# Projection phase: chunk-0 activations interleaved with the weight pieces in one opening sequence, tensor engine chunk loop unrolled

A Trainium2 kernel in raw Bass, reviewed for correctness before it was run.

## The reference

~~~python
import math
import jax, jax.numpy as jnp
from jax import lax
import numpy as np
D_MODEL = 1024
BATCH = 1
SEQ = 2048
DEPTH = 1
DEC_BATCH = 8
DEC_SEQ = 16
PAST_LEN = 512
CHUNK = 64
QBLOCK = 128
N_HEADS = 8
QK_NOPE = 64
QK_ROPE = 32
V_DIM = 64
Q_LORA = 256
KV_LORA = 256
ROPE_THETA = 10000.0
MLA_WIDTH = N_HEADS * V_DIM
ATTN_SCALE = 1.0 / math.sqrt(QK_NOPE + QK_ROPE)
POOL_WINDOWS = (2, 4, 8, 16)
N_POOL_GROUPS = 4
POOL_WIDTH = D_MODEL - MLA_WIDTH
POOL_GROUP_W = POOL_WIDTH // N_POOL_GROUPS
POOL_HIST = max(POOL_WINDOWS) - 1
IN_WIDTH = Q_LORA + KV_LORA + QK_ROPE + POOL_WIDTH
D_FF = 2816
CONV_W = 3
PLE_DIM = 256
ALPHA = (2 * DEPTH) ** 0.25
BETA = (8 * DEPTH) ** -0.25
LN_EPS = 1e-5
RMS_EPS = 1e-6
NEG = -1e30
kernel_name = "mla_pool_convffn_deepnorm_stream_step"
def rms_norm(x, g):
    xf = x.astype(jnp.float32)
    y = xf * lax.rsqrt(jnp.mean(xf * xf, axis=-1, keepdims=True) + RMS_EPS)
    return (y * g.astype(jnp.float32)).astype(x.dtype)
def layer_norm(x, g, b):
    xf = x.astype(jnp.float32)
    mu = jnp.mean(xf, axis=-1, keepdims=True)
    var = jnp.mean(jnp.square(xf - mu), axis=-1, keepdims=True)
    y = (xf - mu) * lax.rsqrt(var + LN_EPS)
    return (y * g.astype(jnp.float32) + b.astype(jnp.float32)).astype(x.dtype)
def rope_tables(pos):
    inv = 1.0 / (ROPE_THETA ** (jnp.arange(0, QK_ROPE, 2, dtype=jnp.float32) / QK_ROPE))
    ang = pos.astype(jnp.float32)[:, None] * inv[None, :]
    return jnp.cos(ang), jnp.sin(ang)
def apply_rope(x, cos, sin):
    half = x.shape[-1] // 2
    x1, x2 = x[..., :half], x[..., half:]
    c, s = cos.astype(x.dtype), sin.astype(x.dtype)
    return jnp.concatenate([x1 * c - x2 * s, x2 * c + x1 * s], axis=-1)
def prompt_attention(q, k, v, pos):
    B, S, H, Dk = q.shape
    nb = S // QBLOCK
    qb = q.reshape(B, nb, QBLOCK, H, Dk).transpose(1, 0, 2, 3, 4)
    k_chunk = pos // CHUNK
    q_chunk = (pos // CHUNK).reshape(nb, QBLOCK)
    def one_block(args):
        qi, qc = args
        s = jnp.einsum('bqhd,bkhd->bhqk', qi, k).astype(jnp.float32) * ATTN_SCALE
        mask = k_chunk[None, :] <= qc[:, None]
        s = jnp.where(mask[None, None], s, NEG)
        p = jax.nn.softmax(s, axis=-1).astype(v.dtype)
        return jnp.einsum('bhqk,bkhd->bqhd', p, v)
    o = lax.map(one_block, (qb, q_chunk))
    return o.transpose(1, 0, 2, 3, 4).reshape(B, S, H, V_DIM)
def sample_attention(q_nope, q_rope, c_all, kr_all, w_kv_b, q_pos):
    L = c_all.shape[1]
    w = w_kv_b.reshape(KV_LORA, N_HEADS, QK_NOPE + V_DIM)
    w_uk, w_uv = w[..., :QK_NOPE], w[..., QK_NOPE:]
    q_lat = jnp.einsum('bqhn,lhn->bqhl', q_nope, w_uk)
    s = (jnp.einsum('bqhl,bkl->bhqk', q_lat, c_all)
         + jnp.einsum('bqhr,bkr->bhqk', q_rope, kr_all)).astype(jnp.float32) * ATTN_SCALE
    mask = (jnp.arange(L) // CHUNK)[None, :] <= (q_pos // CHUNK)[:, None]
    s = jnp.where(mask[None, None], s, NEG)
    p = jax.nn.softmax(s, axis=-1).astype(c_all.dtype)
    o_lat = jnp.einsum('bhqk,bkl->bqhl', p, c_all)
    return jnp.einsum('bqhl,lhv->bqhv', o_lat, w_uv)
def pool_mix(u_ext, n_hist, pos0, w_pool, s_pool):
    B, L, _ = u_ext.shape
    T = L - n_hist
    G, C = N_POOL_GROUPS, POOL_GROUP_W
    ug = u_ext.astype(jnp.float32).reshape(B, L, G, C)
    cs = jnp.concatenate([jnp.zeros((B, 1, G, C), jnp.float32), jnp.cumsum(ug, axis=1)], axis=1)
    win = np.array(POOL_WINDOWS, dtype=np.int32)
    j = np.arange(T, dtype=np.int32)[:, None]
    hi = np.broadcast_to(n_hist + j + 1, (T, G))
    lo = np.maximum(hi - win[None, :], 0)
    cnt = np.minimum(win[None, :], pos0 + j + 1).astype(np.float32)
    gi = np.arange(G)[None, :]
    win_sum = cs[:, hi, gi] - cs[:, lo, gi]
    d = win_sum / jnp.asarray(cnt)[None, :, :, None] - ug[:, n_hist:]
    y = jnp.einsum('btgc,gcd->btgd', d.astype(u_ext.dtype), w_pool)
    return y.reshape(B, T, POOL_WIDTH) * s_pool
def conv_ffn(h, conv_hist, w_up, w_dw, b_dw, w_down):
    up = h @ w_up
    T = up.shape[1]
    ext = jnp.concatenate([conv_hist.astype(up.dtype), up], axis=1)
    c = ext[:, 0:T] * w_dw[0] + ext[:, 1:T + 1] * w_dw[1] + ext[:, 2:T + 2] * w_dw[2] + b_dw
    a, b = jnp.split(c, 2, axis=-1)
    return (jax.nn.silu(a) * b) @ w_down, ext[:, -(CONV_W - 1):]
def layer(x, pe, pos0, ckv_hist, kr_hist, pool_hist, conv_hist, lp):
    (w_in, g_q, w_q_b, g_kv, w_kv_b, w_pool, s_pool, w_o, ln1_g, ln1_b,
     w_up, w_dw, b_dw, w_down, w_pg, w_pe, ln2_g, ln2_b) = lp
    B, T, _ = x.shape
    pos = pos0 + jnp.arange(T, dtype=jnp.int32)
    cos, sin = rope_tables(pos)
    z = x @ w_in
    q_a, c_raw, kr_raw, u = jnp.split(z, [Q_LORA, Q_LORA + KV_LORA, Q_LORA + KV_LORA + QK_ROPE], axis=-1)
    q = (rms_norm(q_a, g_q) @ w_q_b).reshape(B, T, N_HEADS, QK_NOPE + QK_ROPE)
    q_nope = q[..., :QK_NOPE]
    q_rope = apply_rope(q[..., QK_NOPE:], cos[:, None, :], sin[:, None, :])
    c = rms_norm(c_raw, g_kv)
    kr = apply_rope(kr_raw, cos, sin)
    if ckv_hist is None:
        kv = (c @ w_kv_b).reshape(B, T, N_HEADS, QK_NOPE + V_DIM)
        k = jnp.concatenate([kv[..., :QK_NOPE],
                             jnp.broadcast_to(kr[:, :, None, :], (B, T, N_HEADS, QK_ROPE))], axis=-1)
        qf = jnp.concatenate([q_nope, q_rope], axis=-1)
        o = prompt_attention(qf, k, kv[..., QK_NOPE:], pos)
        u_ext, n_hist = u, 0
    else:
        c_all = jnp.concatenate([ckv_hist.astype(c.dtype), c], axis=1)
        kr_all = jnp.concatenate([kr_hist.astype(kr.dtype), kr], axis=1)
        o = sample_attention(q_nope, q_rope, c_all, kr_all, w_kv_b, pos)
        u_ext, n_hist = jnp.concatenate([pool_hist.astype(u.dtype), u], axis=1), POOL_HIST
    pool_out = pool_mix(u_ext, n_hist, pos0, w_pool, s_pool)
    new_pool = u_ext[:, -POOL_HIST:]
    mix = jnp.concatenate([o.reshape(B, T, MLA_WIDTH), pool_out], axis=-1) @ w_o
    x1 = layer_norm(ALPHA * x + mix, ln1_g, ln1_b)
    ffn, new_conv = conv_ffn(x1, conv_hist, w_up, w_dw, b_dw, w_down)
    ple = jax.nn.sigmoid(x1 @ w_pg) * (pe @ w_pe)
    x2 = layer_norm(ALPHA * x1 + ffn + ple, ln2_g, ln2_b)
    return x2, c, kr, new_pool, new_conv
def setup_inputs(seed: int = 0) -> dict:
    key = jax.random.key(seed)
    ks = jax.random.split(key, 32)
    f32 = jnp.float32
    nrm = lambda k, shape, std: jax.random.normal(k, shape, f32) * std
    return {
        "x_prompt": nrm(ks[0], (BATCH, SEQ, D_MODEL), 1.0),
        "x_sample": nrm(ks[1], (DEC_BATCH, DEC_SEQ, D_MODEL), 1.0),
        "cache_ckv": nrm(ks[2], (DEPTH, DEC_BATCH, PAST_LEN, KV_LORA), 1.0),
        "cache_krope": nrm(ks[3], (DEPTH, DEC_BATCH, PAST_LEN, QK_ROPE), 1.0),
        "state_pool": nrm(ks[4], (DEPTH, DEC_BATCH, POOL_HIST, POOL_WIDTH), 1.0),
        "state_ffn_conv": nrm(ks[5], (DEPTH, DEC_BATCH, CONV_W - 1, 2 * D_FF), 1.0),
        "p_prompt": nrm(ks[6], (DEPTH, BATCH, SEQ, PLE_DIM), 1.0),
        "p_sample": nrm(ks[7], (DEPTH, DEC_BATCH, DEC_SEQ, PLE_DIM), 1.0),
        "w_in": nrm(ks[8], (DEPTH, D_MODEL, IN_WIDTH), D_MODEL ** -0.5),
        "g_q": 1.0 + nrm(ks[9], (DEPTH, Q_LORA), 0.02),
        "w_q_b": nrm(ks[10], (DEPTH, Q_LORA, N_HEADS * (QK_NOPE + QK_ROPE)), Q_LORA ** -0.5),
        "g_kv": 1.0 + nrm(ks[11], (DEPTH, KV_LORA), 0.02),
        "w_kv_b": nrm(ks[12], (DEPTH, KV_LORA, N_HEADS * (QK_NOPE + V_DIM)), KV_LORA ** -0.5),
        "w_pool": nrm(ks[13], (DEPTH, N_POOL_GROUPS, POOL_GROUP_W, POOL_GROUP_W), POOL_GROUP_W ** -0.5),
        "s_pool": 1.0 + nrm(ks[14], (DEPTH, POOL_WIDTH), 0.02),
        "w_o": nrm(ks[15], (DEPTH, D_MODEL, D_MODEL), BETA * D_MODEL ** -0.5),
        "ln1_g": 1.0 + nrm(ks[16], (DEPTH, D_MODEL), 0.02),
        "ln1_b": nrm(ks[17], (DEPTH, D_MODEL), 0.02),
        "w_up": nrm(ks[18], (DEPTH, D_MODEL, 2 * D_FF), D_MODEL ** -0.5),
        "w_dw": nrm(ks[19], (DEPTH, CONV_W, 2 * D_FF), CONV_W ** -0.5),
        "b_dw": nrm(ks[20], (DEPTH, 2 * D_FF), 0.02),
        "w_down": nrm(ks[21], (DEPTH, D_FF, D_MODEL), BETA * D_FF ** -0.5),
        "w_pg": nrm(ks[22], (DEPTH, D_MODEL, D_MODEL), D_MODEL ** -0.5),
        "w_pe": nrm(ks[23], (DEPTH, PLE_DIM, D_MODEL), BETA * PLE_DIM ** -0.5),
        "ln2_g": 1.0 + nrm(ks[24], (DEPTH, D_MODEL), 0.02),
        "ln2_b": nrm(ks[25], (DEPTH, D_MODEL), 0.02),
    }
def reference(x_prompt, x_sample, cache_ckv, cache_krope, state_pool, state_ffn_conv, p_prompt, p_sample,
              w_in, g_q, w_q_b, g_kv, w_kv_b, w_pool, s_pool, w_o, ln1_g, ln1_b,
              w_up, w_dw, b_dw, w_down, w_pg, w_pe, ln2_g, ln2_b):
    n_past = cache_ckv.shape[2]
    hp, hs = x_prompt, x_sample
    ckv_p, kr_p, pool_p, conv_p = [], [], [], []
    ckv_s, kr_s, pool_s, conv_s = [], [], [], []
    for i in range(DEPTH):
        lp = (w_in[i], g_q[i], w_q_b[i], g_kv[i], w_kv_b[i], w_pool[i], s_pool[i], w_o[i],
              ln1_g[i], ln1_b[i], w_up[i], w_dw[i], b_dw[i], w_down[i], w_pg[i], w_pe[i],
              ln2_g[i], ln2_b[i])
        zero_conv = jnp.zeros((hp.shape[0], CONV_W - 1, 2 * D_FF), hp.dtype)
        hp, c1, k1, pl1, cv1 = layer(hp, p_prompt[i], 0, None, None, None, zero_conv, lp)
        hs, c2, k2, pl2, cv2 = layer(hs, p_sample[i], n_past, cache_ckv[i], cache_krope[i],
                                     state_pool[i], state_ffn_conv[i], lp)
        ckv_p.append(c1); kr_p.append(k1); pool_p.append(pl1); conv_p.append(cv1)
        ckv_s.append(c2); kr_s.append(k2); pool_s.append(pl2); conv_s.append(cv2)
    return (hp, hs,
            jnp.stack(ckv_p), jnp.stack(kr_p), jnp.stack(pool_p), jnp.stack(conv_p),
            jnp.stack(ckv_s), jnp.stack(kr_s), jnp.stack(pool_s), jnp.stack(conv_s))
_drawn_inputs = setup_inputs
def setup_inputs(seed=0):
    import zlib
    import numpy as np
    out = dict(_drawn_inputs(seed))
    spreads = {}
    factors = {'cache_krope': 4.322,
     'g_q': 8.0,
     'g_kv': 2.817,
     's_pool': 8.0,
     'ln1_g': 2.822,
     'ln1_b': 2.811,
     'b_dw': 7.138,
     'ln2_g': 2.847,
     'ln2_b': 2.806}
    for name, (base, spread) in spreads.items():
        noise = np.random.default_rng([zlib.crc32(name.encode()), seed]).standard_normal(out[name].shape)
        drawn = base * np.exp(spread * noise) if base else spread * noise
        out[name] = __import__('jax').numpy.asarray(drawn.astype(out[name].dtype))
    for name, factor in factors.items():
        out[name] = (out[name] * factor).astype(out[name].dtype)
    return out
~~~

## The kernel before

This version passed the check below.

Parts that the change does not touch are left out, as marked.

~~~python
from contextlib import ExitStack
import concourse.bass as bass
from concourse import mybir
F32 = mybir.dt.float32
F32R = mybir.dt.float32r
ACT = mybir.ActivationFunctionType
ALU = mybir.AluOpType
AX = mybir.AxisListType
P = 128
D = 1024
KD = D // P
SEQ = 2048
ROWS, NEW, PAST = 8, 16, 512
SAMPLE = ROWS * NEW
TOK = SEQ + SAMPLE
LORA = 256
ROPE = 32
NOPE = 64
VD = 64
HEADS = 8
MLA = HEADS * VD
POOLS = (2, 4, 8, 16)
HIST = 15
FF = 2816
FT = FF // P
PLE = 256
CW = 512
CHUNKS = SEQ // CW
ALPHA = 2.0 ** 0.25
SCALE = (NOPE + ROPE) ** -0.5
NEG = -1e30
ds = bass.ds
class Arena:
    def __init__(self, nc, ctx, tag):
        self.nc, self.ctx, self.tag = nc, ctx, tag
    def sb(self, name, shape, dt=F32):
        return self.ctx.enter_context(self.nc.sbuf_tensor(f"{self.tag}_{name}", shape, dt))
    def bank(self, name):
        return self.ctx.enter_context(self.nc.psum_tensor(f"{self.tag}_{name}", [P, 512], F32))
    def sem(self, name):
        return self.nc.alloc_semaphore(name=f"{self.tag}_{name}")
def take(eng, met):
    eng.sem_inc(met, 1)
def f32(ap):
    return ap.bitcast(F32)
def product(pe, out, pairs, rhs_pairs, first, last, **kw):
    (lh, ll), (rh, rl) = pairs, rhs_pairs
    pe.matmul(out, lh, rh, start=first, stop=False, **kw)
    pe.matmul(out, ll, rh, start=False, stop=False, **kw)
    return pe.matmul(out, lh, rl, start=False, stop=last, **kw)
def at(c, per, k):
    return (c + 2) * per + k + 1
UNITS = ("u3", "u2", "u1", "u0", "c0", "c1", "q0", "q1", "kr")
UNIT_BANK = (0, 1, 2, 3, 0, 1, 2, 3, 0)
NU = len(UNITS)
RAW = 4
W_PIECES = 2 * 8 + 1 + 1
def nth(c, per, k):
    return (c + 1) * per + k + 1
def phase_project(nc, g):
    with ExitStack() as ctx:
        ar = Arena(nc, ctx, "pj")
        sb, bank, sem = ar.sb, ar.bank, ar.sem
        raw = sb("raw", [P, RAW, CW])
        w_hi = sb("w_hi", [P, 8, KD, P], F32R)
        w_lo = sb("w_lo", [P, 8, KD, P], F32R)
        wk_hi = sb("wk_hi", [P, KD, 64], F32R)
        wk_lo = sb("wk_lo", [P, KD, 64], F32R)
        wp_hi = sb("wp_hi", [P, 4, P], F32R)
        wp_lo = sb("wp_lo", [P, 4, P], F32R)
        x_hi = sb("x_hi", [P, 2, KD, CW], F32R)
        x_lo = sb("x_lo", [P, 2, KD, CW], F32R)
        u = sb("u", [P, 4, 16 + CW])
# ... lines 74 to 119 left out
        SAMPLE_C = CHUNKS
        PJ_EPS = 1e-6
# ... lines 122 to 125 left out
            else:
                m = n
                w_dst += [(w_hi[:, m, 4 * h:4 * h + 4, :], w_lo[:, m, 4 * h:4 * h + 4, :]) for h in range(2)]
        w_dst.append((wp_hi[:, :, :], wp_lo[:, :, :]))
        assert len(w_dst) == W_PIECES and W_PIECES % 2 == 0
        def unit_w(n, k):
            if UNITS[n] == "kr":
                return wk_hi[:, k, :], wk_lo[:, k, :]
            m = n
            return w_hi[:, m, k, :], w_lo[:, m, k, :]
        def x_slot(k):
            return (W_PIECES + k) % RAW
        def x_piece(c, k):
            return W_PIECES + c * KD + k
        def x_use(c, k):
            return len(range(x_slot(k), W_PIECES, 2 * RAW)) + k // RAW + 1 + c * (KD // RAW)
        def w_raw(m):
            s = m % (2 * RAW)
            return raw[:, s, :] if s < RAW else lat[:, s - RAW, :]
        def rows16(ap):
            return ap.rearrange("p (r t) -> p r t", t=NEW)
        def rows32(ap):
            return ap.rearrange("p (r t) -> p r t", t=32)
        block = ctx.enter_context(nc.Block())
        @block.sync
        def _(sp):
            sp.dma_start(gains[:, :], g["gains"]).then_inc(const_in, 16)
            sp.dma_start(inv_cnt[:, :, :, :], g["inv_cnt"]).then_inc(const_in, 16)
            for m in range(W_PIECES):
                if m >= 2 * RAW and m % 2:
                    sp.wait_ge(split_odd, (m - 2 * RAW) // 2 + 1)
                elif m >= 2 * RAW:
                    sp.wait_ge(split_lo, m - 2 * RAW + 1)
                sp.dma_start(w_raw(m), g["w_in_p"][m]).then_inc(landed[m % (2 * RAW)], 16)
            for s, n in ((st_lat[0], 2), (st_lat[1], 2), (st_kr, 1), (st_pool[0], 2), (st_pool[1], 2)):
                sp.sem_inc(s, 16 * n)
            def load_x(c, first=False):
                for k in range(KD):
                    if first and k in (1, 3):
                        sp.wait_ge(split_odd, (x_piece(0, k) - RAW) // 2 + 1)
                    sp.wait_ge(split_lo, x_piece(c, k) - RAW + 1)
                    sp.dma_start(raw[:, x_slot(k), :], g["x_t"][k * P:(k + 1) * P, ds(c * CW, CW)])\
                      .then_inc(landed[x_slot(k)], 16)
            def load_trig(c):
                sp.dma_start(trig[:, :], g["trig_k"][:, ds(c * CW, CW)]).then_inc(trig_in, 16)
            def store_pool(c, width):
                for i in range(4):
                    sp.wait_ge(pool_ev, nth(c, 4, i))
                    row = MLA + (3 - i) * P
                    sp.dma_start(g["mix_t"][row:row + P, ds(c * CW, width)], pool_o[:, i % 2, 0:width])\
                      .then_inc(st_pool[i % 2], 16)
            def store(c, width):
                for i in range(4):
                    dst = (g["c_t"], g["qn_t"])[i // 2]
                    sp.wait_ge(normed, nth(c, 4, i))
                    take(sp, met)
                    sp.dma_start(dst[(i % 2) * P:(i % 2 + 1) * P, ds(c * CW, width)], latn[:, i % 2, 0:width])\
                      .then_inc(st_lat[i % 2], 16)
                sp.wait_ge(kr_ready, nth(c, 1, 0))
                sp.dma_start(g["kr_t"][:, ds(c * CW, width)], kr_t[:, 2, 0:width]).then_inc(st_kr, 16)
            load_x(0, first=True)
            load_trig(0)
            with sp.Fori(0, CHUNKS - 1) as c:
                load_x(c + 1)
                store_pool(c, CW)
                sp.wait_ge(kr_mul, nth(c, 2, 1))
                load_trig(c + 1)
                store(c, CW)
            last = CHUNKS - 1
            load_x(SAMPLE_C)
            sp.wait_ge(diff, nth(last, 4, 3))
            sp.dma_start(g["pool_p"], u[:, :, CW + 1:CW + 16]).then_inc(st_hist, 16)
            sp.wait_ge(st_hist, 16)
            for grp in range(4):
                sp.dma_start(rows32(u[:, grp, 0:ROWS * 32])[:, :, 1:16], g["pool_hist"][:, grp]).then_inc(hist_in, 16)
            store_pool(last, CW)
            sp.wait_ge(kr_mul, nth(last, 2, 1))
            load_trig(SAMPLE_C)
# ... lines 204 to 213 left out
        def _(pool):
            pool.sem_inc(tmp_lo, 8)
            def split_x(c, par):
                for k in range(KD):
                    pool.wait_ge(split_hi, x_piece(c, k) + 1)
                    pool.tensor_tensor(x_lo[:, par, k, :], raw[:, x_slot(k), :], f32(x_hi[:, par, k, :]),
                                       ALU.subtract).then_inc(split_lo, 1)
            def tmp(c, i, src, width):
                pool.wait_ge(tmp_hi, nth(c, 8, i))
                pool.tensor_tensor(t_lo[:, i % 4, 0:width], src[:, 0:width], f32(t_hi[:, i % 4, 0:width]),
                                   ALU.subtract).then_inc(tmp_lo, 1)
            def chunk(c, par, width, more=True):
                for i in range(4):
                    tmp(c, i, dif[:, i % 2, :], width)
                if more:
                    split_x(c + 1, 1 - par)
                for i in range(4):
                    tmp(c, 4 + i, sq[:, :], width)
            for m in range(0, W_PIECES, 2):
                hi, lo = w_dst[m]
                pool.wait_ge(split_hi, m + 1)
                pool.tensor_tensor(lo, w_raw(m).rearrange("p (a b) -> p a b", a=hi.shape[1]), f32(hi),
                                   ALU.subtract).then_inc(split_lo, 2)
            split_x(0, 0)
            with pool.Fori(0, CHUNKS // 2) as it:
                chunk(2 * it, 0, CW)
                chunk(2 * it + 1, 1, CW)
            chunk(SAMPLE_C, 0, SAMPLE, more=False)
        @block.scalar
        def _(act):
            for s, n in ((evac, 8), (squared, 4), (tmp_hi, 8), (root, 2), (pool_ev, 4)):
                act.sem_inc(s, n)
            def split_x(c, par):
                for k in range(KD):
                    act.wait_ge(landed[x_slot(k)], 16 * x_use(c, k))
                    if k == 0:
                        act.wait_ge(unit_done, nth(c - 2, NU, NU - 1))
                    act.activation(x_hi[:, par, k, :], raw[:, x_slot(k), :], ACT.Copy).then_inc(split_hi, 1)
            def keep_u(c, i, width, sample):
                act.wait_ge(unit_done, nth(c, NU, i))
# ... lines 254 to 258 left out
                else:
                    act.wait_ge(step, nth(c, 11, 0))
                    act.activation(u[:, 3 - i, 16:16 + width], src, ACT.Copy).then_inc(evac, 1)
            def difference(c, i, width):
                act.wait_ge(diff, nth(c, 4, i))
# ... lines 264 to 274 left out
            def pooled(c, i, width):
                act.wait_ge(tmp_used, nth(c, 8, i))
                act.wait_ge(st_pool[i % 2], nth(c, 2, i // 2 - 1) * 16)
                act.activation(pool_o[:, i % 2, 0:width], ps_pool[i % 2][:, 0:width], ACT.Copy,
                               scale=gains[:, 4 + 3 - i:5 + 3 - i]).then_inc(pool_ev, 1)
            def chunk(c, par, width, sample=False):
                for i in range(4):
                    keep_u(c, i, width, sample)
                    if i > 0:
                        difference(c, i - 1, width)
                difference(c, 3, width)
                if not sample:
                    split_x(c + 1, 1 - par)
                for i in range(4):
                    latent(c, i, width)
                    pooled(c, i, width)
                for i in range(2):
                    act.wait_ge(var_eps, nth(c, 2, i))
                    act.activation(rstd[:, i, 0:width], rstd[:, i, 0:width], ACT.Sqrt).then_inc(root, 1)
            act.wait_ge(const_in, 32)
            for m in range(W_PIECES):
                hi, _ = w_dst[m]
                act.wait_ge(landed[m % (2 * RAW)], 16 * (m // (2 * RAW) + 1))
                act.activation(hi, w_raw(m).rearrange("p (a b) -> p a b", a=hi.shape[1]),
                               ACT.Copy).then_inc(split_hi, 1)
            for k in range(KD):
                act.wait_ge(landed[x_slot(k)], 16 * x_use(0, k))
                act.activation(x_hi[:, 0, k, :], raw[:, x_slot(k), :], ACT.Copy).then_inc(split_hi, 1)
            with act.Fori(0, CHUNKS // 2) as it:
                chunk(2 * it, 0, CW)
                chunk(2 * it + 1, 1, CW)
            chunk(SAMPLE_C, 0, SAMPLE, sample=True)
        @block.vector
        def _(dve):
            dve.memset(u[:, :, :], 0.0).then_inc(cleared, 1)
            dve.memset(f32(ones[:, :]), 1.0).then_inc(cleared, 1)
            for s, n in ((kr_mul, 2), (kr_ready, 1), (var_eps, 2), (rs, 2), (normed, 4), (step, 11), (diff, 4),
                         (fixed, 9)):
                dve.sem_inc(s, n)
            dve.wait_ge(cleared, 2)
            for m in range(1, W_PIECES, 2):
                hi, lo = w_dst[m]
                dve.wait_ge(split_hi, m + 1)
                dve.tensor_tensor(lo, w_raw(m).rearrange("p (a b) -> p a b", a=hi.shape[1]), f32(hi),
                                  ALU.subtract).then_inc(split_odd, 1)
            dve.wait_ge(const_in, 32)
            def normalise(c, j, width):
                dve.wait_ge(tmp_used, nth(c, 8, 4 + 2 * j + 1))
                dve.wait_ge(normed, nth(c - 1, 4, 2 * j + 1))
                dve.tensor_scalar(rstd[:, j, 0:width], ps_stat[j][:, 0:width], 1.0 / LORA, PJ_EPS,
                                  ALU.mult, ALU.add).then_inc(var_eps, 1)
                dve.wait_ge(root, nth(c, 2, j))
                dve.reciprocal(rstd[:, j, 0:width], rstd[:, j, 0:width]).then_inc(rs, 1)
                dve.wait_ge(rs, nth(c, 2, j))
                for i in (2 * j, 2 * j + 1):
                    dve.wait_ge(evac, nth(c, 8, 4 + i))
                    dve.wait_ge(st_lat[i % 2], nth(c, 2, j - 1) * 16)
                    dve.scalar_tensor_tensor(out=latn[:, i % 2, 0:width], in0=lat[:, i, 0:width],
                                             scalar=gains[:, i:i + 1], in1=rstd[:, j, 0:width],
                                             op0=ALU.mult, op1=ALU.mult).then_inc(normed, 1)
            def pool_group(c, i, width, sample, done):
# ... lines 336 to 361 left out
                else:
                    main.then_inc(fixed, 1)
                    dve.tensor_tensor(fix[:, :], src[:, 16:32], inv_cnt[:, 0, grp, :], ALU.mult).then_inc(fixed, 1)
                    dve.wait_ge(fixed, nth(c, 9, 2 * i + 1))
                    dve.tensor_tensor(dif[:, i % 2, 0:16], fix[:, :], u[:, grp, 16:32], ALU.subtract)\
                       .then_inc(diff, 1)
                return done
            def chunk(c, width, sample=False):
                done = 1
                if not sample:
# ... lines 372 to 375 left out
                if not sample:
                    dve.wait_ge(diff, nth(c, 4, 3))
                    dve.tensor_copy(inv_cnt[:, 0, :, :], inv_cnt[:, 1, :, :]).then_inc(fixed, 1)
                    dve.wait_ge(fixed, nth(c, 9, 8))
                dve.wait_ge(unit_done, nth(c, NU, 8))
# ... lines 381 to 387 left out
                dve.wait_ge(kr_mul, nth(c, 2, 1))
                dve.wait_ge(st_kr, nth(c - 1, 1, 0) * 16)
                dve.tensor_tensor(kr_t[:, 2, 0:width], kr_t[:, 0, 0:width], kr_t[:, 1, 0:width], ALU.add)\
                   .then_inc(kr_ready, 1)
                normalise(c, 0, width)
                normalise(c, 1, width)
            with dve.Fori(0, CHUNKS) as c:
                chunk(c, CW)
            dve.sem_inc(step, 1)
            chunk(SAMPLE_C, SAMPLE, sample=True)
        @block.tensor
        def _(pe):
            pe.sem_inc(unit_done, NU)
            pe.sem_inc(tmp_used, 8)
            pe.wait_ge(cleared, 2)
            pe.wait_ge(split_odd, W_PIECES // 2)
            def squares(c, i, width):
                pe.wait_ge(tmp_lo, nth(c, 8, 4 + i))
                if i % 2 == 0:
                    pe.wait_ge(var_eps, nth(c - 1, 2, i // 2))
                out = ps_stat[i // 2][:, 0:width]
                pe.matmul(out, ones[:, :], t_hi[:, i, 0:width], start=i % 2 == 0, stop=False)
                pe.matmul(out, ones[:, :], t_lo[:, i, 0:width], start=False, stop=i % 2 == 1).then_inc(tmp_used, 1)
            def pooling(c, i, width):
                pe.wait_ge(tmp_lo, nth(c, 8, i))
                pe.wait_ge(pool_ev, nth(c, 4, i - 2))
                product(pe, ps_pool[i % 2][:, 0:width], (wp_hi[:, 3 - i, :], wp_lo[:, 3 - i, :]),
                        (t_hi[:, i, 0:width], t_lo[:, i, 0:width]), True, True).then_inc(tmp_used, 1)
            def chunk(c, par, width):
                for n in range(NU):
                    if n in (6, 7):
                        pooling(c, 2 * n - 12, width)
                        pooling(c, 2 * n - 11, width)
                    if n == 8:
                        squares(c, 0, width)
                        squares(c, 1, width)
                    m = 64 if UNITS[n] == "kr" else P
                    b = UNIT_BANK[n]
                    if n == 0:
                        pe.wait_ge(kr_mul, nth(c - 1, 2, 1))
                    elif n < 4:
                        pe.wait_ge(evac, nth(c - 1, 8, 4 + n))
                        pe.wait_ge(squared, nth(c - 1, 4, n))
                    else:
                        pe.wait_ge(evac, nth(c, 8, n - 4))
                    if n == 8:
                        pe.wait_ge(squared, nth(c, 4, 0))
                    for k in range(KD):
                        if n == 0:
                            pe.wait_ge(split_lo, x_piece(c, k) + 1)
                        mm = product(pe, ps[b][0:m, 0:width], unit_w(n, k),
                                     (x_hi[:, par, k, 0:width], x_lo[:, par, k, 0:width]), k == 0, k == KD - 1)
                    mm.then_inc(unit_done, 1)
                squares(c, 2, width)
                squares(c, 3, width)
            with pe.Fori(0, CHUNKS // 2) as it:
                chunk(2 * it, 0, CW)
                chunk(2 * it + 1, 1, CW)
            chunk(SAMPLE_C, 0, SAMPLE)
HD_W = 8
OUT_RING = 4
H_BANKS = 4
ORDER = (0, 8, 1, 9, 2, 10, 3, 11, 4, 12, 5, 13, 6, 14, 7, 15)
UNITS_H = [(CHUNKS, n) for n in range(HEADS)] + [(c, n) for c in range(CHUNKS) for n in ORDER]
Q_UNITS = [i for i, (_, n) in enumerate(UNITS_H) if n < 8]
Q_INDEX = {i: m for m, i in enumerate(Q_UNITS)}
SLOTS = len(UNITS_H) - HEADS
KEYS = PAST + NEW
KT = PAST // P
ROW_PITCH, ROW_BASE, LATENT_AT = 7, 5, 2
SPLIT_AT = (3, 5, 7, 9)
def phase_heads(nc, g):
    assert KEYS // 64 == PAST // 64
    with ExitStack() as ctx:
# ... lines 462 to 536 left out
        LAST_SLOT = ROW_BASE + ROW_PITCH * (ROWS - 1) + 11
        block = ctx.enter_context(nc.Block())
        @block.sync
        def _(sp):
            def load(c, k):
# ... lines 542 to 545 left out
                src = (g["qn_t"], g["c_t"])[k // 2]
                sp.dma_start(raw[:, k, :], src[(k % 2) * P:(k % 2 + 1) * P, c * CW:(c + 1) * CW]).then_inc(landed[k], 16)
            def load_trig(c):
                if c > 0:
                    sp.wait_ge(turned, 2 * (8 * c + 8))
                sp.dma_start(trig[64:128, :], g["trig_k"][:, c * CW:(c + 1) * CW]).then_inc(trig_in, 16)
            def store(i):
# ... lines 553 to 562 left out
                else:
                    dst, src = g["v"][c * CW + (n - 12) * P:c * CW + (n - 11) * P, :], out[:, r, :]
                sp.dma_start(dst, src).then_inc(stored[r], 16)
            def load_keys(r):
                u, new = r % 2, slice(SEQ + r * NEW, SEQ + (r + 1) * NEW)
# ... lines 568 to 587 left out
            for m in range(4):
                sp.dma_start(raw[:, m, :], g["w_hd_p"][m]).then_inc(landed[m], 16)
            for k in range(2):
                sp.dma_start(rot[:, k, 0:SAMPLE], g["qn_t"][k * P:(k + 1) * P, SEQ:TOK]).then_inc(xs_in, 16)
            sp.dma_start(trig_s[64:128, :], g["trig_k"][:, SEQ:TOK]).then_inc(trig_s_in, 16)
            for m in range(4, HD_W):
                sp.dma_start(raw[:, m, :], g["w_hd_p"][m]).then_inc(landed[m], 16)
            load_trig(0)
            for k in range(4):
# ... lines 597 to 626 left out
            for i in range(OUT_RING):
                sp.wait_ge(stored[i], 16 * len([j for j in range(HEADS, len(UNITS_H)) if j % OUT_RING == i]))
            sp.wait_ge(s_stored, 16)
        @block.gpsimd
        def _(pool):
            def split(c, k):
                par, w = (1, SAMPLE) if c == CHUNKS else (c % 2, CW)
                src = rot[:, k, 0:w] if c == CHUNKS else raw[:, k, :]
                pool.wait_ge(xhi, k + 1 if c == CHUNKS else 2 + 4 * c + k + 1)
                pool.tensor_tensor(x_lo[:, par, k, 0:w], src, f32(x_hi[:, par, k, 0:w]), ALU.subtract).then_inc(xlo, 1)
            def key_lows(r):
                u = r % 2
# ... lines 639 to 658 left out
            def weight(m):
                hi, lo = w_dst[m]
                pool.wait_ge(whi, m + 1)
                pool.tensor_tensor(flat(lo), raw[:, m, :], f32(flat(hi)), ALU.subtract).then_inc(wlo_pool, 1)
            weight(0)
            weight(2)
# ... lines 665 to 688 left out
        def _(act):
            def weight(m):
                act.wait_ge(landed[m], 16)
                act.activation(flat(w_dst[m][0]), raw[:, m, :], ACT.Copy).then_inc(whi, 1)
            def split(c, k):
                par, w = (1, SAMPLE) if c == CHUNKS else (c % 2, CW)
# ... lines 695 to 697 left out
                else:
                    act.wait_ge(landed[k], 16 * (c + 2))
                if c in (1, 2, 3):
                    act.wait_ge(done, HEADS + 16 * (c - 1))
                act.activation(x_hi[:, par, k, 0:w], src, ACT.Copy).then_inc(xhi, 1)
            def copy(i):
                _, n = UNITS_H[i]
# ... lines 705 to 813 left out
        def _(dve):
            def weight(m):
                hi, lo = w_dst[m]
                dve.wait_ge(whi, m + 1)
                dve.tensor_tensor(flat(lo), raw[:, m, :], f32(flat(hi)), ALU.subtract).then_inc(wlo_dve, 1)
            def rotate(i):
                n, m, w = UNITS_H[i][1], Q_INDEX[i], width(i)
# ... lines 821 to 1024 left out
QT = SEQ // P
STRIPS = HEADS * CHUNKS
UNITS_A = [(h, c, kt) for h in range(HEADS) for c in range(CHUNKS) for kt in range(4 * c + 4)]
PEAKS = [(h, t, c) for h in range(HEADS) for t in range(QT) for c in range(t // 4 + 1)]
NUA = len(UNITS_A)
HEAD_U = NUA // HEADS
EARLY, LEAD = 10, 22
LAG = 4
S_BANKS, P_RING, H_RING = 3, 4, 6
PIECES = (("k", 0), ("q", 0), ("k", 1), ("q", 1), ("k", 2), ("q", 2), ("v", 0), ("k", 3), ("q", 3))
PIECE_AT = (2, 5, 8, 11, 14, 17, 20, 23, 26)
ROW_AFTER, COPY_AFTER, REC_AFTER, NORM_AFTER = 4, 1, 9, 14
WARM = 12
FINAL = NUA + LAG + NORM_AFTER + 1
NP_ = len(PIECES)
# ... lines 1040 to 1045 left out
LAST_UNIT = [max(i for i, (h, c, _) in enumerate(UNITS_A) if strip(h, c) == s) for s in range(STRIPS)]
LAST_PEAK = [max(n for n, (h, t, _) in enumerate(PEAKS) if strip(h, t // 4) == s) for s in range(STRIPS)]
PEAK_STEP = {n: i for i in range(-EARLY, NUA) for n in peaks_of(i)}
def phase_attend(nc, g):
    with ExitStack() as ctx:
# ... lines 1051 to 1090 left out
        sum_rows, rec_rows_d = g["x1_t"][0:HEADS, :], g["x1_t"][HEADS:2 * HEADS, :]
        def piece(h, s):
            return h * NP_ + s + 1
        def unit_cols(i):
            _, c, kt = UNITS_A[i]
            return max(0, kt - 4 * c) * P, CW
        def peak_width(n):
            _, t, c = PEAKS[n]
            return CW if c < t // 4 else (t % 4 + 1) * P
        def wait_lo(eng, i):
            if i >= 0:
                eng.wait_ge((lo_even, lo_odd)[i % 2], i // 2 + 1)
        def after(s, i, gap):
            return i == LAST_UNIT[s] + LAG + gap
        block = ctx.enter_context(nc.Block())
        @block.sync
        def _(sp):
# ... lines 1108 to 1117 left out
            for c in range(CHUNKS):
# ... lines 1119 to 1122 left out
                if c == 0:
                    sp.dma_start(ident[:, :], g["ident"]).then_inc(const_in, 16)
                if c == 2:
                    sp.dma_start(raw_v[:, :, :], g["v"].rearrange("(t p) n -> p t n", p=P)[:, :, 0:VD]).then_inc(v_in, 16)
            sp.wait_ge(split_lo, piece(0, NP_ - 1))
            load(1)
            for s in range(STRIPS):
# ... lines 1130 to 1141 left out
                if c == 2 and h + 2 < HEADS:
                    sp.wait_ge(split_lo, piece(h + 1, NP_ - 1))
                    load(h + 2)
            store(STRIPS - 1)
# ... lines 1146 to 1157 left out
        def _(pool):
            def split(h, s):
                hi, lo, src = split_ops(h, s)
                pool.wait_ge(split_hi, piece(h, s))
                pool.tensor_tensor(lo, src, f32(hi), ALU.subtract).then_inc(split_lo, 1)
            def normalise(s):
                pool.wait_ge(rec_in, 16 * (s + 1))
# ... lines 1165 to 1184 left out
        def _(act):
# ... lines 1186 to 1189 left out
            def split(h, s):
# ... lines 1191 to 1196 left out
                else:
                    act.wait_ge({"k": k_in, "q": q_in}[kind], h * 16)
                if h >= 2:
                    act.wait_ge(used if PIECES[s][0] == "v" else scored, (h - 1) * HEAD_U)
                act.activation(hi, src, ACT.Copy).then_inc(split_hi, 1)
            def exponentials(i):
                a, b = unit_cols(i)
# ... lines 1204 to 1217 left out
            opening(0)
            act.wait_ge(const_in, 16)
            act.activation(ident_r[:, :], ident[:, :], ACT.Copy).then_inc(ident_hi, 1)
            opening(1)
# ... lines 1222 to 1300 left out
        def _(pe):
# ... lines 1302 to 1306 left out
            def peak(n):
# ... lines 1308 to 1310 left out
                if t % 4 == 0:
                    pe.wait_ge(split_hi, piece(h, max(PIECES.index(("k", c)), PIECES.index(("q", t // 4)))))
                    if h < 2:
                        pe.wait_ge(kr_hi, c + 1 if h == 0 else CHUNKS + 1)
# ... lines 1315 to 1332 left out
            def scores(i):
# ... lines 1334 to 1338 left out
                if kt == 0:
# ... lines 1340 to 1342 left out
                    if h == 1 and c == 0:
                        pe.wait_ge(cleared, 2)
                    pe.wait_ge(split_lo, piece(h, max(PIECES.index(("k", c)), PIECES.index(("q", c)))))
                if i >= S_BANKS:
                    pe.wait_ge(expd, i - S_BANKS + 1)
# ... lines 1348 to 1356 left out
            def values(i):
# ... lines 1358 to 1361 left out
                if kt == 0:
                    pe.wait_ge(split_lo, piece(h, PIECES.index(("v", 0))))
                    if s >= 2:
                        pe.wait_ge(copied, s - 1)
# ... lines 1366 to 1383 left out
TT = TOK // P
LN_EPS = 1e-5
def phase_mix(nc, g):
    with ExitStack() as ctx:
# ... lines 1388 to 1419 left out
        W = [(wo_hi[:, k, :], wo_lo[:, k, :]) for k in range(KD)] + [(we_hi[:, k, :], we_lo[:, k, :]) for k in range(2)] \
            + [(wg_hi[:, k, :], wg_lo[:, k, :]) for k in range(KD)]
        H = (slice(0, 512), slice(512, 1024))
        slot = [n % 4 if n < 10 else 1 + (n - 10) % 3 for n in range(len(W))]
        def wait_piece(eng, n):
            eng.wait_ge(wlo_pool, n // 2 + 1)
            if n > 0:
                eng.wait_ge(wlo_dve, (n + 1) // 2)
        block = ctx.enter_context(nc.Block())
        @block.sync
        def _(sp):
# ... lines 1431 to 1438 left out
            def load_m(t, u):
                sp.dma_start(m_raw[:, u], g["mix_t"].rearrange("(k p) t -> p k t", p=P)[:, :, ds(t * P, P)])\
                  .then_inc(m_in[u], 16)
                sp.dma_start(e_raw[:, u], g["pe_t"].rearrange("(k p) t -> p k t", p=P)[:, :, ds(t * P, P)])\
                  .then_inc(m_in[u], 16)
            def load_x(t, u):
                sp.dma_start(x_raw[:, u, :], g["x"][ds(t * P, P), :]).then_inc(x_in[u], 16)
            def store(t):
# ... lines 1447 to 1452 left out
            for n in range(KD):
                load_w(n)
                if n == 1:
                    load_m(0, 0)
            sp.dma_start(ln_g[:, :], g["ln1_g"]).then_inc(const_in, 16)
            sp.dma_start(ln_b[:, :], g["ln1_b"]).then_inc(const_in, 16)
            sp.dma_start(ident[:, :], g["ident"]).then_inc(const_in, 16)
            load_x(0, 0)
            load_m(1, 1)
            for n in range(KD, len(W)):
                load_w(n)
            sp.wait_ge(split_lo, at(0, 2, 1))
            load_m(2, 0)
            def step(t, u, m, x=True):
# ... lines 1467 to 1469 left out
                if m:
                    sp.wait_ge(split_lo, at(t + 1, 2, 1))
                    load_m(t + 3, 1 - u)
                store(t)
# ... lines 1474 to 1482 left out
        def _(pool):
            for s, n in ((split_lo, 2), (rs, 1), (scaled, 1)):
                pool.sem_inc(s, 2 * n)
            def weight(n):
                hi, lo = W[n]
                pool.wait_ge(whi, n + 1)
                pool.tensor_tensor(lo, work[:, slot[n], :], f32(hi), ALU.subtract).then_inc(wlo_pool, 1)
            def split(t, u):
                for i, (lo, raw, hi) in enumerate(((m_lo[:], m_raw, m_hi[:]), (e_lo[:, u], e_raw, e_hi[:, u]))):
                    pool.wait_ge(split_hi, at(t, 2, i))
                    pool.tensor_tensor(lo, raw[:, u], f32(hi), ALU.subtract).then_inc(split_lo, 1)
            def normalise(t, u, following=None):
                pool.wait_ge(eps, at(t, 1, 0))
# ... lines 1496 to 1502 left out
            for n in range(0, len(W), 2):
# ... lines 1504 to 1506 left out
                if n == 12:
                    split(1, 1)
            pool.wait_ge(const_in, 48)
            pool.wait_ge(powered, 1)
            normalise(0, 0)
# ... lines 1512 to 1517 left out
        def _(act):
# ... lines 1519 to 1523 left out
            def split(t, u, fill):
                act.wait_ge(m_in[u], fill * 32)
                act.wait_ge(mixed, at(t - 1, 1, 0))
                act.activation(m_hi[:], m_raw[:, u], ACT.Copy).then_inc(split_hi, 1)
                act.wait_ge(emb, at(t - 2, 1, 0))
                act.activation(e_hi[:, u], e_raw[:, u], ACT.Copy).then_inc(split_hi, 1)
            def step(t, u, fill=None):
                act.wait_ge(gated, at(t - 1, 1, 0))
# ... lines 1532 to 1544 left out
            for n in range(len(W)):
# ... lines 1546 to 1548 left out
                if n == 13:
                    split(1, 1, 1)
            act.wait_ge(wlo_pool, len(W) // 2)
            act.wait_ge(wlo_dve, len(W) // 2)
            with act.Fori(0, 7) as it:
                step(2 * it, 0, it + 2)
# ... lines 1555 to 1559 left out
        def _(dve):
# ... lines 1561 to 1563 left out
            def weight(n):
                hi, lo = W[n]
                dve.wait_ge(whi, n + 1)
                dve.tensor_tensor(lo, work[:, slot[n], :], f32(hi), ALU.subtract).then_inc(wlo_dve, 1)
            def statistics(t, u, fill):
                dve.wait_ge(mixed, at(t, 1, 0))
# ... lines 1570 to 1609 left out
            for n in range(1, len(W), 2):
                weight(n)
                if n == 13:
                    dve.wait_ge(wlo_pool, 5)
                    statistics(0, 0, 1)
            dve.wait_ge(const_in, 48)
            dve.wait_ge(wlo_pool, len(W) // 2)
            centre(0, 0)
            shift(0, 0)
# ... lines 1619 to 1624 left out
        def _(pe):
            for s, n in ((mixed, 1), (emb, 1), (turned, 2), (gated, 1)):
                pe.sem_inc(s, 2 * n)
            def mix(t, first=False, parts=range(KD)):
                for k in parts:
                    if k == 0:
                        pe.wait_ge(split_lo, at(t, 2, 0))
                        pe.wait_ge(resid, at(t - 1, 2, 1))
                    if first:
# ... lines 1634 to 1637 left out
                    if k == KD - 1:
                        mm.then_inc(mixed, 1)
            def embed(t, u, first=False):
                if first:
                    wait_piece(pe, KD + 1)
                pe.wait_ge(split_lo, at(t, 2, 1))
                pe.wait_ge(prod, at(t - 1, 2, 1))
                for k in range(2):
# ... lines 1646 to 1649 left out
            def turn(t, u):
                pe.wait_ge(shifted, at(t, 1, 0))
                for i in range(2):
# ... lines 1653 to 1656 left out
                    mm.then_inc(turned, 1)
            def gates(t, first=False):
                pe.wait_ge(sig, at(t - 1, 2, 1))
                for k in range(KD):
# ... lines 1661 to 1675 left out
            mix(1)
            pe.wait_ge(const_in, 48)
            turn(0, 0)
            embed(0, 0, True)
# ... lines 1680 to 1687 left out
BLOCKS = (6, 6, 5)
FIRST = (0, 6, 12)
BW = BLOCKS[0] * P
CHW = BW // 2
PAIRS_F = FT // 2
UNITS_F = 3 * FT
RAWS = 3
XRAWS = 4
EVEN, DOWN, ODD = (0, 1), (2, 3), (4, 5)
LAST = PAIRS_F - 1
def phase_ffn(nc, g):
    assert sum(BLOCKS) == TT and UNITS_F % RAWS == 0
    with ExitStack() as ctx:
# ... lines 1701 to 1739 left out
        H = (slice(0, 512), slice(512, 1024))
# ... lines 1741 to 1756 left out
        def _(sp):
            def load_w(b, n, register=None):
                i = n if register is None else n + 6 * register
                sp.wait_ge(wlo, b * UNITS_F + i + 1)
                sp.dma_start(w_raw[:, n % RAWS, :], g["w_ffn_p"][i] if register is None else
                             g["w_ffn_p"].rearrange("n p c -> p n c")[:, ds(i, 1), :]).then_inc(w_in[n % RAWS], 16)
            def load_x(b, pieces=range(KD)):
                w = BLOCKS[b] * P
                for k in pieces:
# ... lines 1766 to 1777 left out
            for b in range(3):
                if b == 0:
# ... lines 1780 to 1783 left out
                    load_w(b, 2)
                    sp.dma_start(taps[:, :, :, :], g["taps"]).then_inc(const_in, 16)
                    sp.dma_start(s_hist[:, :, :, :, :], g["conv_hist"]).then_inc(const_in, 16)
                    load_x(b, range(4, KD))
                else:
# ... lines 1789 to 1814 left out
        def opening_units():
            return (0, ODD[0]), (1, ODD[1]), (2, DOWN[0]), (3, DOWN[1])
        def even_units(first, last):
            own = () if first else ((4, ODD[0]), (5, ODD[1]))
            a = 4 if first else 6
            return own, tuple((a + i, EVEN[i]) for i in range(2))
        def odd_units(first, last):
            a = 6 if first else 8
            return () if last else tuple((a + i, DOWN[i]) for i in range(2))
        @block.gpsimd
        def _(pool):
# ... lines 1826 to 1839 left out
            def opening(b, pieces, units):
# ... lines 1841 to 1848 left out
                for n in units:
                    if n not in pieces:
                        weight(b, n, 0, opening_units()[n][1])
            def pair(b, p, n0, base, first=False, last=False):
                for part in even_units(first, last):
                    for n, slot in part:
# ... lines 1855 to 1986 left out
        def _(dve):
# ... lines 1988 to 2056 left out
            def normalise(b):
                T = BLOCKS[b]
# ... lines 2059 to 2127 left out
def kernel(**inputs):
# ... lines 2129 to 2150 left out
    pos = np.concatenate([np.arange(SEQ), np.tile(PAST + np.arange(NEW), ROWS),
# ... lines 2152 to 2198 left out
    g = {k: nc.dram_tensor(f"in_{k}", v.shape, F32, kind="ExternalInput").ap() for k, v in ins.items()}
    g |= {k: nc.dram_tensor(f"out_{k}", s, F32, kind="ExternalOutput").ap() for k, s in outs.items()}
    scratch = {"qn_t": (LORA, TOK), "mix_t": (D, TOK), "q_t": (HEADS * 96, TOK), "k_t": (HEADS * NOPE, SEQ),
               "v": (SEQ, MLA), "x1_t": (D, TOK), "y0": (TOK, D)}
    g |= {k: nc.dram_tensor(f"scratch_{k}", s, F32, kind="Internal").ap() for k, s in scratch.items()}
# ... lines 2204 to 2221 left out
~~~

## The change

The projection phase used to load and split all 18 weight pieces before the first activations, so the tensor engine started late. The new version streams weights and the eight activation pieces of chunk 0 as one ordered list, `OPENING`, through the same eight staging slots, with low parts shared alternately between GpSimd and Vector. The tensor engine waits for each piece just before first using it, and its chunk loop is unrolled in Python so that these waits exist only in chunk 0.

~~~diff
--- before.py
+++ after.py
@@ -54,8 +54,11 @@
 UNIT_BANK = (0, 1, 2, 3, 0, 1, 2, 3, 0)
 NU = len(UNITS)
 RAW = 4
 W_PIECES = 2 * 8 + 1 + 1
+OPENING = [("w", 0)] + [("x", k) for k in range(4)] + [("w", 1)] + [("x", k) for k in range(4, KD)] \
+    + [("w", m) for m in range(2, W_PIECES)]
+PLACE = {piece: j for j, piece in enumerate(OPENING)}
 def nth(c, per, k):
     return (c + 1) * per + k + 1
 def phase_project(nc, g):
     with ExitStack() as ctx:
@@ -137,33 +140,42 @@
             return (W_PIECES + k) % RAW
         def x_piece(c, k):
             return W_PIECES + c * KD + k
         def x_use(c, k):
-            return len(range(x_slot(k), W_PIECES, 2 * RAW)) + k // RAW + 1 + c * (KD // RAW)
-        def w_raw(m):
-            s = m % (2 * RAW)
+            return len(range(x_slot(k), len(OPENING), 2 * RAW)) + k // RAW + 1 + (c - 1) * (KD // RAW)
+        def opening_raw(j):
+            s = j % (2 * RAW)
             return raw[:, s, :] if s < RAW else lat[:, s - RAW, :]
+        def opening_split(j):
+            kind, n = OPENING[j]
+            if kind == "x":
+                return x_hi[:, 0, n, :], x_lo[:, 0, n, :], opening_raw(j)
+            hi, lo = w_dst[n]
+            return hi, lo, opening_raw(j).rearrange("p (a b) -> p a b", a=hi.shape[1])
+        def wait_opened(eng, j):
+            if j % 2:
+                eng.wait_ge(split_odd, j // 2 + 1)
+            else:
+                eng.wait_ge(split_lo, j + 2)
         def rows16(ap):
             return ap.rearrange("p (r t) -> p r t", t=NEW)
         def rows32(ap):
             return ap.rearrange("p (r t) -> p r t", t=32)
         block = ctx.enter_context(nc.Block())
         @block.sync
         def _(sp):
-            sp.dma_start(gains[:, :], g["gains"]).then_inc(const_in, 16)
-            sp.dma_start(inv_cnt[:, :, :, :], g["inv_cnt"]).then_inc(const_in, 16)
-            for m in range(W_PIECES):
-                if m >= 2 * RAW and m % 2:
-                    sp.wait_ge(split_odd, (m - 2 * RAW) // 2 + 1)
-                elif m >= 2 * RAW:
-                    sp.wait_ge(split_lo, m - 2 * RAW + 1)
-                sp.dma_start(w_raw(m), g["w_in_p"][m]).then_inc(landed[m % (2 * RAW)], 16)
+            for j, (kind, n) in enumerate(OPENING):
+                if j >= 2 * RAW:
+                    wait_opened(sp, j - 2 * RAW)
+                src = g["w_in_p"][n] if kind == "w" else g["x_t"][n * P:(n + 1) * P, 0:CW]
+                sp.dma_start(opening_raw(j), src).then_inc(landed[j % (2 * RAW)], 16)
+                if j == 13:
+                    sp.dma_start(gains[:, :], g["gains"]).then_inc(const_in, 16)
+                    sp.dma_start(inv_cnt[:, :, :, :], g["inv_cnt"]).then_inc(const_in, 16)
             for s, n in ((st_lat[0], 2), (st_lat[1], 2), (st_kr, 1), (st_pool[0], 2), (st_pool[1], 2)):
                 sp.sem_inc(s, 16 * n)
-            def load_x(c, first=False):
+            def load_x(c):
                 for k in range(KD):
-                    if first and k in (1, 3):
-                        sp.wait_ge(split_odd, (x_piece(0, k) - RAW) // 2 + 1)
                     sp.wait_ge(split_lo, x_piece(c, k) - RAW + 1)
                     sp.dma_start(raw[:, x_slot(k), :], g["x_t"][k * P:(k + 1) * P, ds(c * CW, CW)])\
                       .then_inc(landed[x_slot(k)], 16)
             def load_trig(c):
@@ -182,10 +194,11 @@
                     sp.dma_start(dst[(i % 2) * P:(i % 2 + 1) * P, ds(c * CW, width)], latn[:, i % 2, 0:width])\
                       .then_inc(st_lat[i % 2], 16)
                 sp.wait_ge(kr_ready, nth(c, 1, 0))
                 sp.dma_start(g["kr_t"][:, ds(c * CW, width)], kr_t[:, 2, 0:width]).then_inc(st_kr, 16)
-            load_x(0, first=True)
             load_trig(0)
+            sp.wait_ge(split_odd, len(OPENING) // 2)
+            sp.wait_ge(split_lo, len(OPENING))
             with sp.Fori(0, CHUNKS - 1) as c:
                 load_x(c + 1)
                 store_pool(c, CW)
                 sp.wait_ge(kr_mul, nth(c, 2, 1))
@@ -228,14 +241,12 @@
                 if more:
                     split_x(c + 1, 1 - par)
                 for i in range(4):
                     tmp(c, 4 + i, sq[:, :], width)
-            for m in range(0, W_PIECES, 2):
-                hi, lo = w_dst[m]
-                pool.wait_ge(split_hi, m + 1)
-                pool.tensor_tensor(lo, w_raw(m).rearrange("p (a b) -> p a b", a=hi.shape[1]), f32(hi),
-                                   ALU.subtract).then_inc(split_lo, 2)
-            split_x(0, 0)
+            for j in range(0, len(OPENING), 2):
+                hi, lo, src = opening_split(j)
+                pool.wait_ge(split_hi, j + 1)
+                pool.tensor_tensor(lo, src, f32(hi), ALU.subtract).then_inc(split_lo, 2)
             with pool.Fori(0, CHUNKS // 2) as it:
                 chunk(2 * it, 0, CW)
                 chunk(2 * it + 1, 1, CW)
             chunk(SAMPLE_C, 0, SAMPLE, more=False)
@@ -290,17 +301,13 @@
                     pooled(c, i, width)
                 for i in range(2):
                     act.wait_ge(var_eps, nth(c, 2, i))
                     act.activation(rstd[:, i, 0:width], rstd[:, i, 0:width], ACT.Sqrt).then_inc(root, 1)
+            for j in range(len(OPENING)):
+                hi, _, src = opening_split(j)
+                act.wait_ge(landed[j % (2 * RAW)], 16 * (j // (2 * RAW) + 1))
+                act.activation(hi, src, ACT.Copy).then_inc(split_hi, 1)
             act.wait_ge(const_in, 32)
-            for m in range(W_PIECES):
-                hi, _ = w_dst[m]
-                act.wait_ge(landed[m % (2 * RAW)], 16 * (m // (2 * RAW) + 1))
-                act.activation(hi, w_raw(m).rearrange("p (a b) -> p a b", a=hi.shape[1]),
-                               ACT.Copy).then_inc(split_hi, 1)
-            for k in range(KD):
-                act.wait_ge(landed[x_slot(k)], 16 * x_use(0, k))
-                act.activation(x_hi[:, 0, k, :], raw[:, x_slot(k), :], ACT.Copy).then_inc(split_hi, 1)
             with act.Fori(0, CHUNKS // 2) as it:
                 chunk(2 * it, 0, CW)
                 chunk(2 * it + 1, 1, CW)
             chunk(SAMPLE_C, 0, SAMPLE, sample=True)
@@ -311,13 +318,12 @@
             for s, n in ((kr_mul, 2), (kr_ready, 1), (var_eps, 2), (rs, 2), (normed, 4), (step, 11), (diff, 4),
                          (fixed, 9)):
                 dve.sem_inc(s, n)
             dve.wait_ge(cleared, 2)
-            for m in range(1, W_PIECES, 2):
-                hi, lo = w_dst[m]
-                dve.wait_ge(split_hi, m + 1)
-                dve.tensor_tensor(lo, w_raw(m).rearrange("p (a b) -> p a b", a=hi.shape[1]), f32(hi),
-                                  ALU.subtract).then_inc(split_odd, 1)
+            for j in range(1, len(OPENING), 2):
+                hi, lo, src = opening_split(j)
+                dve.wait_ge(split_hi, j + 1)
+                dve.tensor_tensor(lo, src, f32(hi), ALU.subtract).then_inc(split_odd, 1)
             dve.wait_ge(const_in, 32)
             def normalise(c, j, width):
                 dve.wait_ge(tmp_used, nth(c, 8, 4 + 2 * j + 1))
                 dve.wait_ge(normed, nth(c - 1, 4, 2 * j + 1))
@@ -399,9 +405,8 @@
         def _(pe):
             pe.sem_inc(unit_done, NU)
             pe.sem_inc(tmp_used, 8)
             pe.wait_ge(cleared, 2)
-            pe.wait_ge(split_odd, W_PIECES // 2)
             def squares(c, i, width):
                 pe.wait_ge(tmp_lo, nth(c, 8, 4 + i))
                 if i % 2 == 0:
                     pe.wait_ge(var_eps, nth(c - 1, 2, i // 2))
@@ -414,8 +419,10 @@
                 product(pe, ps_pool[i % 2][:, 0:width], (wp_hi[:, 3 - i, :], wp_lo[:, 3 - i, :]),
                         (t_hi[:, i, 0:width], t_lo[:, i, 0:width]), True, True).then_inc(tmp_used, 1)
             def chunk(c, par, width):
                 for n in range(NU):
+                    if c == 0 and n == 6:
+                        wait_opened(pe, PLACE["w", W_PIECES - 1])
                     if n in (6, 7):
                         pooling(c, 2 * n - 12, width)
                         pooling(c, 2 * n - 11, width)
                     if n == 8:
@@ -432,18 +439,21 @@
                         pe.wait_ge(evac, nth(c, 8, n - 4))
                     if n == 8:
                         pe.wait_ge(squared, nth(c, 4, 0))
                     for k in range(KD):
-                        if n == 0:
+                        if c == 0 and n == 0:
+                            wait_opened(pe, PLACE["x", k])
+                        elif n == 0:
                             pe.wait_ge(split_lo, x_piece(c, k) + 1)
+                        if c == 0 and k % 4 == 0 and 2 * n + k // 4 < W_PIECES - 1:
+                            wait_opened(pe, PLACE["w", 2 * n + k // 4])
                         mm = product(pe, ps[b][0:m, 0:width], unit_w(n, k),
                                      (x_hi[:, par, k, 0:width], x_lo[:, par, k, 0:width]), k == 0, k == KD - 1)
                     mm.then_inc(unit_done, 1)
                 squares(c, 2, width)
                 squares(c, 3, width)
-            with pe.Fori(0, CHUNKS // 2) as it:
-                chunk(2 * it, 0, CW)
-                chunk(2 * it + 1, 1, CW)
+            for c in range(CHUNKS):
+                chunk(c, c % 2, CW)
             chunk(SAMPLE_C, 0, SAMPLE)
 HD_W = 8
 OUT_RING = 4
 H_BANKS = 4
~~~

## The check

The check is the build for the chip, then a run in the instruction-level simulator with its race detector on. The run must end, and the outputs must be finite and agree with the reference within bounds. The ways it can end:

A. it passes
B. a data race: two accesses to the same memory (SBUF, PSUM or DRAM) that nothing orders, a PSUM bank conflict among them
C. a semaphore race: a wait that different increments can meet, or an increment or clear that is not ordered with a wait and can change what the wait sees
D. deadlock or hang: instructions wait on each other for ever, whether the build finds the cycle, the simulator stops, or the run times out
E. NaN or inf turns up in an output or on the way
F. wrong values: finite, but they differ from the reference by more than the check allows
G. a read of memory that was never written or still holds another tile's data, or an access out of bounds
H. the build refuses the kernel: no space, an operand or instruction that the hardware rules do not allow, or a check of the builder such as low-precision accumulation
I. the chip stops the program with an error

## The review, before the run

**Sequence and counts.** `OPENING` has 1+4+1+4+16 = 26 entries: w0 at 0, x0–x3 at 1–4, w1 at 5, x4–x7 at 6–9, w2–w17 at 10–25. ScalarE adds 26 to `split_hi`. GpSimd does the 13 even entries with `.then_inc(split_lo, 2)`, giving 26. Vector does the 13 odd ones, giving `split_odd` = 13. The old code also left `split_hi` and `split_lo` at 26, so `x_piece(1, 0)` = 26 still fits every later wait.

**`wait_opened`.** Even j needs `split_lo >= j + 2`: j=0 gives 2, j=24 gives 26. Odd j needs `j // 2 + 1`: j=1 gives 1, j=25 gives 13. Each semaphore has one incrementing engine, so no wait can be met by a foreign increment.

**Staging reuse in the opening.** Entry j≥8 waits for `wait_opened(sp, j - 2 * RAW)`. The low-part subtract waited on `split_hi`, so both readers have finished. At most one DMA is in flight per `landed` semaphore, and ScalarE waits for `16 * (j // 8 + 1)`.

**Handover to steady state.** `x_slot` gives 2,3,0,1. The opening uses raw slots 0 and 1 four times and slots 2 and 3 three times. `x_use(1, 0)` = 3+0+1+0 = 4, and `x_use(1, 2)` = 4+0+1 = 5. Both are right, and each later chunk adds 2. Before `load_x(1)`, SP waits for `split_odd` 13 and `split_lo` 26, so all raw slots are free.

**Least trusted place: `lat` as staging.** Entries 20–23 (w12–w15) sit in `lat[0..3]`, which `latent` later overwrites. The tensor engine used to wait for all odd splits up front, and no longer does. Unit 4 needs only w8 and w9 (entries 16 and 17), so `unit_done` for c0 does not prove that GpSimd has finished reading entry 20.

ScalarE's `chunk`, however, runs `split_x(c + 1, 1 - par)` before any `latent`. That waits for `landed` of chunk 1, whose DMA SP issues only after `sp.wait_ge(split_lo, len(OPENING))` and the matching `split_odd` wait. Every staging read is therefore ordered before the first `lat` write. The path holds through DMA issue and completion.

**Tensor waits.**
- Chunk 0, unit 0 waits for each `PLACE["x", k]`.
- Every unit waits at k=0 and k=4 for pieces 2n and 2n+1, matching the half-unit layout of `w_dst`.
- kr (n=8) waits for piece 16, and k=4 is excluded by `< W_PIECES - 1`.
- `wp` is piece 17, waited for at n=6 before the first `pooling`.
- Later chunks read weights already waited for, and their x pieces are all split by GpSimd, as `split_lo, x_piece(c, k) + 1` expects.

**Deadlock.** The opening depends only on SP, ScalarE, GpSimd and Vector, never on a tensor result. Vector's `cleared` wait is on its own memsets. The constants are issued at j=13, and ScalarE and Vector wait for them only after their opening loops. SP's new waits precede `load_x(1)`, and GpSimd's opening needs nothing from that load.

**Unrolling.** c is now an integer, so `c == 0` is a plain Python test. Chunk parity is still 0,1,0,1 and then 0 for the sample. `nth(-1, 2, 1)` = 2 is met by the initial `kr_mul` increment. `evac` starts at 8 and covers `nth(-1, 8, 4 + n)`. On ScalarE, c stays a register expression, and `c - 1` resembles the existing `c - 2`.

**PSUM, shapes, numerics.** Banks and start/stop flags are unchanged, and waits inside an accumulation group existed before. The x operands are `[P, CW]` on all three sides. The arithmetic of each split is the same; Vector now does some of the x pieces with the instruction it already used for weights. No SBUF allocation is added in the lines shown.

**Left-over names.** The visible uses of `w_raw` and `first=True` are gone.

Chances: A 93%, B 3%, C 1%, D 1%, E 0.3%, F 0.7%, G 0.3%, H 0.5%, I 0.2%.

Forecast: A

## The result

The version passed the check. It also gave the right result on a Trainium2 chip.

## Why

The check passed, and the version also gave the right result on a chip. No run with a part left out is shown, so the slips below are worked out from the code and were not run.

**Counts at the seam.** `OPENING` has 26 entries. GpSimd does 13 with `.then_inc(split_lo, 2)`, so `split_lo` ends at 26. ScalarE leaves `split_hi` at 26. `x_piece(1, 0)` is 18 + 8 = 26, so the steady-state waits start from the right base. This needs `len(OPENING)` to be even and equal to `W_PIECES + KD`, which it is.

**Landing counts.** Raw slot 2 takes entries 2, 10 and 18, so the first load of chunk 1 is its fourth landing. The new `x_use(1, 0)` gives 3 + 0 + 1 + 0 = 4. The old formula would have given 2 + 0 + 1 + 2 = 5. In code order, SP loads piece k=0 and later k=4 into that slot, while ScalarE splits k=0 first. ScalarE would have waited for the fifth landing. SP would have held that load until `split_lo` reached 27, which GpSimd can only supply after ScalarE's split of k=0. That is a deadlock (not run).

**Handover of the raw slots.** Chunk 1's k=1 goes to raw slot 3, last used by entry 19, whose low part is Vector's. The wait inside `load_x` looks only at `split_lo`, so it does not show that Vector has finished entry 19. `sp.wait_ge(split_odd, len(OPENING) // 2)` closes this. Without it that DMA could overwrite bytes Vector was still reading (not run).

**`lat` as staging and as data.** Entries 20 to 23 sit in `lat`. The tensor engine no longer waits for every odd split first, and its unit 4 needs only entries 16 and 17. ScalarE's `split_x(c + 1, 1 - par)` stands before the first `latent`. It waits on `landed` for chunk 1, and SP issues those loads only after `split_odd` is 13 and `split_lo` is 26. So both readers of `lat` have finished before ScalarE writes it.

**`x_lo` changes writer.** In the opening Vector writes the `x_lo` pieces at odd entries, starting with x0 at entry 1. For chunk 2 GpSimd rewrites the same half. The tensor engine waits for `PLACE["x", k]` in chunk 0. ScalarE's split of chunk 2 waits at k=0 for `unit_done` of chunk 0. GpSimd waits for `split_hi` of that split. The chain orders Vector's write and read before the rewrite.

**Tensor operands.** For `c == 0`, unit n waits for weight pieces 2n at k=0 and 2n+1 at k=4. The `kr` unit has one piece, 16, and the test `2 * n + k // 4 < W_PIECES - 1` drops the missing second half. Piece 17, the pooling weights, is waited for at n=6 before the first `pooling`. Later chunks reuse the weights.

**Unrolling.** `for c in range(CHUNKS)` makes c a Python integer, so the `c == 0` branches are decided at build time. The parity `c % 2` matches the old pairs.

The result does not show how much of the order the race detector tested, nor whether the change is faster.

## On a chip

The page "DMA: Bandwidth & Descriptors" of the Trainium skill says that two transfers in flight on one semaphore can meet a wait early. By the code each `landed` slot has one load in flight and `const_in` is waited for at its full 32. The reported right result on a chip agrees, though no repeated runs or timings are shown.

## The review in hindsight

The forecast was right. The deciding step was the one on `lat`: "unit_done for c0 does not prove that GpSimd has finished reading entry 20". It then found the order that does hold, from SP's two handover waits through the loads of chunk 1 to `split_x`, which precedes the first `latent`. The landing counts were also worked with numbers at the seam.

Two points were thinner. The review notes that Vector now does some x pieces, but does not trace the `x_lo` half that Vector writes in the opening and GpSimd rewrites for chunk 2. The `unit_done` wait in ScalarE's `split_x` closes it, and those lines were in view. The handover was declared safe without saying which part of it was needed: only the `split_odd` wait covers raw slots 3 and 1, since `load_x` itself watches `split_lo` alone.

## What to carry to other kernels

When a start-up sequence feeds a steady-state loop through the same slots and semaphores, compute the first steady-state wait on each semaphore from the number of start-up uses of that slot. When the work is split between two engines, check that the hand-over waits on both engines' semaphores, because a loop wait written for one need not cover the last work of the other. When an up-front wait is replaced by waits at first use, list every later write that relied on the old wait and find the new chain for each.
